# A change to a kernel

A Trainium2 kernel in raw Bass. Each change is traced through the code before it is run; then its result is given, and at the end why.

## The inputs

From the reference program:

~~~python
D_MODEL = 1024
BATCH = 1
SEQ = 512
DEPTH = 1
DEC_BATCH = 8
DEC_SEQ = 4
PAST_LEN = 2048
PAGE_SIZE = 128
SSD_HEADS = 8
SSD_HEAD_DIM = 64
SSD_INNER = SSD_HEADS * SSD_HEAD_DIM
SSD_GROUPS = 2
SSD_STATE = 128
SSD_CONV = 4
SSD_CHUNK = 128
CONV_DIM = SSD_INNER + 2 * SSD_GROUPS * SSD_STATE
ATT_HEADS = 8
ATT_HEAD_DIM = 64
ATT_INNER = ATT_HEADS * ATT_HEAD_DIM
IDX_HEADS = 8
IDX_DIM = 64
TOPK_MAX = 256
Q_BLOCK = 128
N_BUCKETS = 32
MAX_DISTANCE = 128
MEM_TOKENS = 256
MEM_HEADS = 4
MEM_HEAD_DIM = 128
MEM_INNER = MEM_HEADS * MEM_HEAD_DIM
PEER_HEADS = 8
PEER_KEYS = 128
PEER_EXPERTS = PEER_KEYS * PEER_KEYS
PEER_HALF = 128
PEER_QDIM = 2 * PEER_HALF
PEER_TOPK = 16
PEER_BLOCK = 128
MIX_WIDTH = SSD_INNER + ATT_INNER
IN_SPLITS = (SSD_INNER, CONV_DIM, SSD_HEADS, ATT_INNER, ATT_INNER, ATT_INNER, IDX_HEADS * IDX_DIM, IDX_DIM, IDX_HEADS)
IN_COLS = sum(IN_SPLITS)
ALPHA = (2.0 * DEPTH) ** 0.25
BETA = (8.0 * DEPTH) ** -0.25
LN_EPS = 1e-5
~~~

The reference program's inputs, by name, type and shape:

~~~text
x_prompt: float32 [1, 512, 1024]
mem_prompt: float32 [1, 256, 1024]
x_sample: float32 [8, 4, 1024]
cache_k: float32 [161, 128, 8, 64]
cache_v: float32 [161, 128, 8, 64]
cache_kidx: float32 [161, 128, 64]
cache_mem_k: float32 [8, 256, 4, 128]
cache_mem_v: float32 [8, 256, 4, 128]
state_ssm: float32 [8, 8, 64, 128]
state_conv: float32 [8, 3, 1024]
page_table: int32 [8, 16]
w_in: float32 [1024, 3664]
conv_w: float32 [4, 1024]
conv_b: float32 [1024]
dt_bias: float32 [8]
a_log: float32 [8]
d_skip: float32 [8]
ssd_norm_w: float32 [512]
rel_bias: float32 [32, 8]
w_out: float32 [1024, 1024]
ln1_g: float32 [1024]
ln1_b: float32 [1024]
w_cq: float32 [1024, 512]
w_ck: float32 [1024, 512]
w_cv: float32 [1024, 512]
w_co: float32 [512, 1024]
ln2_g: float32 [1024]
ln2_b: float32 [1024]
peer_wq: float32 [1024, 2048]
peer_subkeys: float32 [8, 2, 128, 128]
peer_u: float32 [16384, 1024]
peer_v: float32 [16384, 1024]
ln3_g: float32 [1024]
ln3_b: float32 [1024]
~~~

## The kernel

This version passes the check below. Parts that the changes do not touch are left out, as marked.

~~~python
import itertools
from contextlib import ExitStack
import numpy as np
import concourse.bass as bass
from concourse import mybir
F32 = mybir.dt.float32
F32R = mybir.dt.float32r
I32 = mybir.dt.int32
U32 = mybir.dt.uint32
ALU = mybir.AluOpType
ACT = mybir.ActivationFunctionType
AX_X = mybir.AxisListType.X
P = 128
D = 1024
KD = D // P
# ... lines 16 to 29 left out
PH, NKEYS, TOPK = 8, 128, 16
# ... lines 31 to 51 left out
def cols(t):
    return slice(t * P, t * P + rows(t))
# ... lines 54 to 59 left out
    def __call__(self, ins, sem=None):
        sem = self.own if sem is None else sem
        self.count_up(ins, sem)
        self.eng.wait_ge(sem, self.count[id(sem)])
class Ctx:
# ... lines 65 to 71 left out
    def keep(self, stack, name, shape, side="left"):
        return stack.enter_context(self.nc.sbuf_tensor(name, shape, F32, side=side))
    def sem(self, name, software_dma=False):
        s = self.nc.alloc_semaphore(name)
        if not software_dma:
            self.sems.append(s)
        return s
# ... lines 79 to 105 left out
def load_kidx(c, eng, first, end, arrived):
    for n in range(first, min(end, NB * NPAGE)):
        b, j = n // NPAGE, n % NPAGE
        half = slice(HD * (b % 2), HD * (b % 2) + HD)
# ... lines 110 to 112 left out
def stage_front(c):
# ... lines 114 to 116 left out
    with ExitStack() as es:
        def sb(name, shape, dt=F32):
            return es.enter_context(nc.sbuf_tensor(name, shape, dt))
# ... lines 120 to 195 left out
        with nc.Block() as block:
# ... lines 197 to 251 left out
            def _(pe):
# ... lines 253 to 395 left out
                def token_scores(t):
                    nk = (t + 1) * P
                    for h in range(H):
                        n, half = t * H + h, slice(HD * (h % 2), HD * (h % 2) + HD)
# ... lines 400 to 612 left out
            def _(dve):
# ... lines 614 to 669 left out
                for t in range(NTILE):
# ... lines 671 to 684 left out
                    link(V.tensor_tensor(dte[0:n, :], last_[0:n, :], acum[0:n, :], ALU.subtract))
                    for q in range(2):
                        link(V.tensor_tensor(seg[0:n, 4 * q:4 * q + 4, 0:n],
                                             bank[2 + q][0:n, 0:4 * n].rearrange("p (h i) -> p h i", h=4),
                                             acum[0:n, 4 * q:4 * q + 4].unsqueeze(2).to_broadcast([n, 4, n]),
                                             ALU.subtract))
# ... lines 691 to 807 left out
def stage_attention(c):
# ... lines 809 to 820 left out
    with ExitStack() as es:
        def sb(name, shape, dt=F32):
            return es.enter_context(nc.sbuf_tensor(name, shape, dt))
# ... lines 824 to 872 left out
        def unit(kind, i, b):
# ... lines 874 to 892 left out
        with nc.Block() as block:
# ... lines 894 to 905 left out
            def _(pe):
                def qk(t, h):
                    n, half, nk = t * H + h, slice(HD * (h % 2), HD * (h % 2) + HD), (t + 1) * P
# ... lines 909 to 985 left out
                def k_step(i):
# ... lines 987 to 998 left out
                    for b in range(HB):
                        pe.wait_ge(*arrived(unit(0, i, b)))
                    for k in range(4):
                        for b in range(HB):
                            kk = slot(unit(0, i, b)).rearrange("p (j k n) -> p k j n", j=UP, k=4)
# ... lines 1004 to 1049 left out
                def v_step(i):
# ... lines 1051 to 1053 left out
                    for b in range(HB):
                        pe.wait_ge(*arrived(unit(1, i, b)))
                    for j in range(UP):
                        for b in range(HB):
                            ins = nc.tensor.matmul(bank[7 - g][b * HT:(b + 1) * HT, :],
                                                   PTS[:, q * UP + j, b * HT:(b + 1) * HT],
                                                   slot(unit(1, i, b))[:, j * 512:(j + 1) * 512],
# ... lines 1061 to 1200 left out
            def _(dve):
# ... lines 1202 to 1280 left out
                def sample_threshold():
# ... lines 1282 to 1286 left out
                    while d:
# ... lines 1288 to 1342 left out
def layer_norm(c, link, r, mv, n, gb, out, pre, sqrt_done, count, done):
# ... lines 1344 to 1350 left out
    link(V.scalar_tensor_tensor(r[0:n, :], r[0:n, :], mv[0:n, 12:13], gb[0:n, 0], ALU.subtract, ALU.mult))
# ... lines 1352 to 1354 left out
def stage_mix_memory(c):
# ... lines 1356 to 1358 left out
    with ExitStack() as es:
        def sb(name, shape, dt=F32):
            return es.enter_context(nc.sbuf_tensor(name, shape, dt))
# ... lines 1362 to 1389 left out
        with nc.Block() as block:
# ... lines 1391 to 1683 left out
            def _(dve):
                V = nc.vector
                link = Link(dve, d_own)
                def norm1(i):
# ... lines 1688 to 1690 left out
                    for half in range(2):
                        cs = slice(half * 512, (half + 1) * 512)
# ... lines 1693 to 1697 left out
                def norm2(i):
                    n = rows(i)
                    dve.wait_ge(s["co_mm"], i + 1)
                    for half in range(2):
                        cs = slice(half * 512, (half + 1) * 512)
# ... lines 1703 to 1746 left out
class Router:
    def __init__(self, c, dve, link):
        self.c, self.V, self.link = c, c.nc.vector, link
    def top16(self, val, idx, x):
        V, link = self.V, self.link
        link(V.max(val[:, 0:8], x))
        link(V.max_index(idx[:, 0:8], val[:, 0:8], x))
        link(V.match_replace(x, val[:, 0:8], x, PICKED))
        link(V.max(val[:, 8:16], x))
        link(V.max_index(idx[:, 8:16], val[:, 8:16], x))
    def part(self, x, found, head, res, part):
        V, link, b = self.V, self.link, self.c.route
        i16, gi = found
        i = head % BATCH
        if part == 0:
            self.top16(b.v16[:, 0], i16[:, i, 0], x[:, 0:NKEYS])
        elif part == 1:
            self.top16(b.v16[:, 1], i16[:, i, 1], x[:, NKEYS:2 * NKEYS])
            link(V.tensor_tensor(b.cand[:].rearrange("p (a b) -> p a b", a=TOPK),
                                 b.v16[:, 0].unsqueeze(2).to_broadcast([P, TOPK, TOPK]),
                                 b.v16[:, 1].unsqueeze(1).to_broadcast([P, TOPK, TOPK]), ALU.add))
        else:
            self.top16(res[:, 2, head * TOPK:(head + 1) * TOPK], gi[:, i], b.cand[:])
    def head(self, x, found, head, res):
        for part in range(3):
            self.part(x, found, head, res, part)
    def convert(self, found, n):
        V, link, b = self.V, self.link, self.c.route
        i16, gi = found
        link(V.tensor_scalar(b.ab[:, 0:n, 0], gi[:, 0:n], 4, None, ALU.logical_shift_right))
        link(V.tensor_scalar(b.ab[:, 0:n, 1], gi[:, 0:n], TOPK - 1, None, ALU.bitwise_and))
        link(V.tensor_copy(b.abf[:, 0:n], b.ab[:, 0:n]))
        link(V.tensor_copy(b.i16f[:, 0:n], i16[:, 0:n]))
    def pick(self, head, res):
        V, link, b, i = self.V, self.link, self.c.route, head % BATCH
        link(V.tensor_tensor(b.eq[:].rearrange("p q s n -> p (q s) n"),
                             b.abf[:, i].rearrange("p q s -> p (q s)").unsqueeze(2).to_broadcast([P, 2 * TOPK, TOPK]),
                             self.c.iota[:, 0:TOPK].unsqueeze(1).to_broadcast([P, 2 * TOPK, TOPK]), ALU.is_equal))
        link(V.tensor_tensor(b.eq[:], b.eq[:], b.i16f[:, i].unsqueeze(2).to_broadcast([P, 2, TOPK, TOPK]), ALU.mult))
        link(V.reduce_sum(res[:, 0:2, head * TOPK:(head + 1) * TOPK], b.eq[:], AX_X))
    def rows_of(self, res, first, n, out):
        V, link, b, s = self.V, self.link, self.c.route, slice(first, first + n)
        link(V.scalar_tensor_tensor(b.idf[:, 0:n], res[:, 1, s], float(NKEYS), res[:, 0, s], ALU.mult, ALU.add))
        src = b.idf[:, 0:n]
        link(V.tensor_copy(out, src.rearrange("p (g s) -> p g s", s=GS) if n == 64 else src), self.c.ids_ready)
class RouteBuffers:
    def __init__(self, c, stack):
        def sb(name, shape, dt=F32):
            return stack.enter_context(c.nc.sbuf_tensor(name, shape, dt))
        self.v16, self.cand = sb("v16", [P, 2, TOPK]), sb("cand", [P, TOPK * TOPK])
        self.first, self.second, self.sample = ((sb("i16_" + n, [P, k, 2, TOPK], U32), sb("gi_" + n, [P, k, TOPK], U32))
                                                for n, k in (("first", BATCH), ("second", BATCH), ("sample", 2)))
        self.ab, self.abf = sb("ab", [P, BATCH, 2, TOPK], U32), sb("abf", [P, BATCH, 2, TOPK])
        self.i16f, self.eq = sb("i16f", [P, BATCH, 2, TOPK]), sb("eq", [P, 2, TOPK, TOPK])
        self.res = c.vecs[:, 0:3 * PH * TOPK].rearrange("p (q n) -> p q n", q=3)
        self.idf = c.vecs[:, 3 * PH * TOPK:3 * PH * TOPK + 64]
        self.SS = sb("S_sample", [P, 2, 2 * NKEYS])
BATCH = 4
ROUTED = 7
GS = 4
NG = NKEYS // GS
GR = GS + 1
def score_programs(c, room):
    nc, A, bank = c.nc, c.A, c.bank
    NJ = 2 * PH
    RING = WQ_RING
    S, hH, hL = c.S, c.hH, c.hL
    sizes = (RING * KD * P, NJ * NKEYS, 2 * NT, 2 * ROUTED * NKEYS)
    ends = list(itertools.accumulate(sizes))
    part = [room[:, end - n:end] for n, end in zip(sizes, ends)]
    wq = c.wq
    sk = part[1].rearrange("p (j n) -> p j n", j=NJ)
    qp = part[2].rearrange("p (i n) -> p i n", i=2)
    S0 = part[3]
    SS = c.route.SS
    sk_in, q_mm, q_ev = c.sem("sk_in"), c.sem("rq_mm"), c.sem("rq_ev")
    wq_in = c.wq_in
    s_mm, s_ev = c.sem("rs_mm"), c.sem("rs_ev")
    h_split, d_own = c.sem("h_split"), c.sem("score_dve")
    u, uH, uL = c.u, c.uH, c.uL
# ... lines 1827 to 1835 stand in the diff
                sp.wait_ge(q_mm, j - RING + 1)
                sp.dma_start(wq[:, j % RING], A["wq_blk"][j]).then_inc(wq_in[j % RING], 16)
            if j == 1:
                sp.dma_start(sk[:], A["subkeysT"]).then_inc(sk_in, 16)
        for q in range(1, 4):
            sp.dma_start(c.h[q * NS:(q + 1) * NS, STILE], c.h[0:NS, STILE]).then_inc(c.h_rep, 16)
        for n in range(RAW):
            sp.dma_start(u[:, n], A["uT"][n]).then_inc(c.u_in[n], 16)
    def pe_scores(pe):
        def scores(j):
            pe.wait_ge(q_ev, j + 1)
            if j == 0:
                pe.wait_ge(sk_in, 16)
            if j >= 2:
                pe.wait_ge(s_ev, 2 * (j - 1))
            quarter = slice(j // 2 % 4 * NS, (j // 2 % 4 + 1) * NS)
            for t in range(NTILE):
                dst = bank[4 + j % 2][:, t * P:(t + 1) * P] if t < STILE else bank[6 + j % 2][quarter, 0:P]
                ins = nc.tensor.matmul(dst, qp[:, j % 2, cols(t)], sk[:, j], start=True, stop=True)
            ins.then_inc(s_mm, 1)
        for j in range(NJ):
            pe.wait_ge(wq_in[j % RING], 16 * (j // RING + 1))
            if j >= 2:
                pe.wait_ge(q_ev, j - 1)
            for q in range(1 if j < EARLY_Q else 0, 2):
                for k in range(KD):
                    ins = nc.tensor.matmul(c.pair(j % 2)[:, q], wq[:, j % RING, k],
                                           c.hT[:, k, q * HALF:(q + 1) * HALF],
                                           start=k == 0, stop=k == KD - 1)
            ins.then_inc(q_mm, 1)
            if j:
                scores(j - 1)
        scores(NJ - 1)
    def act_scores(act):
        def scores(j):
            act.wait_ge(s_mm, j + 1)
            if j == 2 * ROUTED:
                act.wait_ge(h_split, 2 * KD)
            quarter = slice(j // 2 % 4 * NS, (j // 2 % 4 + 1) * NS)
            dst, i = (S0, j) if j < 2 * ROUTED else (c.S0_last, j - 2 * ROUTED)
            nc.scalar.activation(dst[:, i * NKEYS:(i + 1) * NKEYS], bank[4 + j % 2][:, 0:P], ACT.Copy)
            nc.scalar.activation(SS[quarter, j // 8, (j % 2) * NKEYS:(j % 2 + 1) * NKEYS],
                                 bank[6 + j % 2][quarter, 0:P], ACT.Copy).then_inc(s_ev, 1)
            nc.scalar.activation(S[:, :, j * NKEYS:(j + 1) * NKEYS],
                                 bank[4 + j % 2][:, P:STILE * P].rearrange("p (t n) -> p t n", t=STILE - 1),
                                 ACT.Copy).then_inc(s_ev, 1)
        for j in range(NJ):
            act.wait_ge(q_mm, j + 1)
            if j >= 2:
                act.wait_ge(s_mm, j - 1)
            nc.scalar.activation(qp[:, j % 2].rearrange("p (c t) -> p c t", c=2), c.pair(j % 2),
                                 ACT.Copy).then_inc(q_ev, 1)
            if j:
                scores(j - 1)
        for n in range(AHEAD):
            act.wait_ge(c.u_in[n], 16)
            nc.scalar.activation(uH[:, n], u[:, n], ACT.Copy).then_inc(c.u_hi, 1)
        scores(NJ - 1)
    def dve_scores(dve):
        V = nc.vector
        for k in range(KD):
            V.tensor_copy(hH[:, k], c.hT[:, k, P:SEQ]).then_inc(h_split, 1)
            dve.wait_ge(h_split, 2 * k + 1)
            V.tensor_tensor(hL[:, k], c.hT[:, k, P:SEQ], hH[:, k].bitcast(F32), ALU.subtract).then_inc(h_split, 1)
        dve.wait_ge(h_split, 2 * KD)
        b = c.route
        router = Router(c, dve, Link(dve, d_own))
        for h in range(ROUTED):
            dve.wait_ge(s_ev, 4 * (h + 1))
            keys = slice(h * 2 * NKEYS, (h + 1) * 2 * NKEYS)
            router.head(S0[:, keys], b.first, h, c.res0)
            router.head(S[:, 0, keys], b.second, h, b.res)
            if h == BATCH - 1:
                router.convert(b.first, BATCH)
                for i in range(BATCH):
                    router.pick(i, c.res0)
                router.rows_of(c.res0, 0, 64, c.ids[:, 0:NG // 2, 0:GS])
                router.convert(b.second, BATCH)
                for i in range(BATCH):
# ... lines 1915 to 1920 stand in the diff
ND = SEQ - P
GCOL = GS * ND
UNIT = 4
U_STEP = 4
TSTEP = P // (UNIT * U_STEP)
LEAD = 4
STEP_COLS = ((2, 1) * 4, (5, 5, 5, 5, 5, 5, 4, 4), (5,) * 8, (4, 3) * 4)
# ... lines 1928 to 1933 stand in the diff
RB = 3
# ... lines 1935 to 1941 stand in the diff
NDOT = NG * GR
def at(r, step, base):
    return base if r is None else r * step + base
def dot_at(k):
    return (k // GS, k % GS) if k < NG * GS else (k - NG * GS, GS)
def gather_u(c, pool, k):
    g, s = dot_at(k)
    pool.wait_ge(c.ids_ready, 1 + min(k // 64, 2))
    if k >= RG:
        pool.wait_ge(c.dot_done, k - RG + 1)
# ... lines 1952 to 1962 stand in the diff
    with ExitStack() as es:
        def sb(name, shape, dt=F32):
            return es.enter_context(nc.sbuf_tensor(name, shape, dt))
        u, uH, uL = c.u, c.uH, c.uL
        u_in, u_hi, u_split = c.u_in, c.u_hi, c.u_split
        a = c.acts
        slot_ij = c.bcol[:].rearrange("p b n -> p (b n)").rearrange("p (u q t) -> p u q t", u=PUNIT, q=2)
        slot_g = [c.tri, c.low]
        b = c.route
# ... lines 1972 to 1978 stand in the diff
            "g_pre", "g_exp", "res", "res_mm", "slots"))
        BUNIT = TB // UNIT
        NUNIT = ND // UNIT
        pool_scores, sp_scores, pe_scores, act_scores, dve_scores = score_programs(
            c, c.G[:])
        column = [bank[i] for i in (0, 1, 6, 7)]
        def gates_of(p):
            return c.res0[:, 2] if p == 0 else b.res[:, 2] if p < STILE else c.resS[:, 2]
        def steps(columns, dot, tile_pre, gates_out, tile_gates, slots_in, unit, route, flush):
            n = k = 0
            for n in range(LEAD):
                columns(n)
            n = LEAD
            for p in range(STILE):
                for st in range(TSTEP):
                    nc_, nd = STEP_COLS[p][st], STEP_DOTS[p][st]
                    routed, gates = st == (0 if p else 5), st == (0 if p else 7)
                    if routed:
                        tile_pre(p)
                    for i in range(max(U_STEP, nc_, nd)):
                        if i < nc_:
                            columns(n)
                            n += 1
                        if i < nd:
                            dot(k)
                            k += 1
                        if routed and i == 0:
                            gates_out(p)
                        if gates and i == 1:
                            tile_gates(p)
                        if st == 0 and i == 4 and p:
                            slots_in(p)
                        if st and i < U_STEP:
                            if p:
                                unit(p, st, i)
                            route(p, st, i)
                    if st == 0:
                        for i in range(U_STEP):
                            route(p, st, i)
                        for i in range(U_STEP if p else 0):
                            unit(p, st, i)
            tile_pre(STILE)
            for i, more in enumerate(TAIL_DOTS):
                columns(n)
                n += 1
                for _ in range(more):
                    dot(k)
                    k += 1
                flush(i)
                if i == 0:
                    gates_out(STILE)
                if i == 1:
                    tile_gates(STILE)
            assert n == NKEYS and k == NDOT
        def unit_of(p, st, i):
            return ((p - 1) * TSTEP + st) * U_STEP + i
        def nothing(*_):
            return None
        with nc.Block() as block:
            @block.sync
            def _(sp):
                sp_scores(sp)
                def columns(n):
                    if n >= RAW:
                        sp.wait_ge(u_split, n - RAW + 1)
                        sp.dma_start(u[:, n % RAW], A["uT"][n]).then_inc(u_in[n % RAW], 16)
                steps(columns, *[nothing] * 8)
                sp.wait_ge(res_ready, STILE)
                for j in range(2):
                    sp.dma_start(c.v_raw[j], A["v_rows"][j]).then_inc(c.v_in[j], 16)
                for i in range(2):
                    sp.wait_ge(G_stored[i], 16 * STORES * (NTB // 2))
                for i in range(RA):
                    sp.wait_ge(a_stored[i], 16 * len(range(i, GS, RA)))
                sp.dma_start(c.G_group[0], A["gates"][0]).then_inc(c.G_in[0], 16)
                sp.dma_start(c.a_group[0], A["acts"][0:GS].rearrange("j p t -> p j t")).then_inc(c.G_in[0], 16)
# ... lines 2055 to 2069 stand in the diff
                def high_u(n):
                    act.wait_ge(u_in[n % RAW], 16 * (n // RAW) + 16)
                    if n >= RU:
                        act.wait_ge(u_mm, n - RU + 1)
                    nc.scalar.activation(uH[:, n % RU], u[:, n % RAW], ACT.Copy).then_inc(u_hi, 1)
                def columns(n):
                    if n + AHEAD < NKEYS:
                        high_u(n + AHEAD)
                    act.wait_ge(u_mm, n + 1)
                    if n >= RA:
                        act.wait_ge(a_stored[n % RA], 16 * (n // RA))
                    nc.scalar.activation(a[:, n % RA], column[n % 4][:, 0:ND], ACT.Gelu_apprx_tanh).then_inc(u_act, 1)
                    act.wait_ge(u_act, n + 1)
                    act.dma_start(A["acts"][n], a[:, n % RA]).then_inc(a_stored[n % RA], 16)
                def gates_out(p):
                    act.wait_ge(g_pre, p + 1)
                    nc.scalar.activation(gates_of(p), gates_of(p), ACT.Exp).then_inc(g_exp, 1)
                def slots_in(p):
                    act.wait_ge(res_mm, p)
                    nc.scalar.activation(slot_g[0][:], bank[5][:, 2 * P:3 * P], ACT.Copy)
                    nc.scalar.activation(slot_g[1][:], bank[5][:, 2 * P:3 * P], ACT.Copy, scale=-1.0)
                    nc.scalar.activation(slot_ij.rearrange("p u q t -> p q u t"),
                                         bank[5][:, 0:2 * P].rearrange("p (q u t) -> p q u t", q=2, t=UNIT),
                                         ACT.Copy).then_inc(slots_ready, 1)
                def evict(n):
                    act.wait_ge(g_mm, n + 1)
                    blk, j = n // BUNIT, n % BUNIT
                    if j == 0 and blk >= 2:
                        act.wait_ge(G_stored[blk % 2], 16 * STORES * (blk // 2))
                    nc.scalar.activation(G[:, blk % 2, :, j * UNIT:(j + 1) * UNIT],
                                         bank[2 + n % RB].rearrange("p (j t) -> p j t", t=UNIT),
                                         ACT.Copy).then_inc(g_ev, 1)
                def store(blk, i):
                    if i == 0:
                        act.wait_ge(g_ev, (blk + 1) * BUNIT)
                    part = slice(i * (NG // STORES), (i + 1) * (NG // STORES))
                    act.dma_start(A["gates"][part, :, blk * (GS * TB):(blk + 1) * (GS * TB)].rearrange("g p n -> p g n"),
                                  G[:, blk % 2].rearrange("p (g j) t -> p g (j t)", j=GS)[:, part]
                                  ).then_inc(G_stored[blk % 2], 16)
                def gate(p, n):
                    k, h = n % PUNIT, n % RH
                    act.wait_ge(slots_ready, p)
                    if n >= RH:
                        act.wait_ge(g_mm, n - RH + 1)
                    for q in range(BY_DVE, UNIT):
                        ins = nc.scalar.activation(hot[:, h, UNIT + q], c.iota[:], ACT.Abs,
                                                   bias=slot_ij[:, k, 1, q:q + 1], scale=-1.0)
                    ins.then_inc(distance, 1)
                    act.wait_ge(hot_ready, n + 1)
                    for q in range(BY_DVE):
                        nc.scalar.activation(hot[:, h, UNIT + q], hot[:, h, UNIT + q], ACT.Copy,
                                             scale=slot_g[0][:, k * UNIT + q:k * UNIT + q + 1])
                    act.wait_ge(distance, n + 1)
                    for q in range(BY_DVE, UNIT):
                        m = k * UNIT + q
                        ins = nc.scalar.activation(hot[:, h, UNIT + q], hot[:, h, UNIT + q], ACT.Relu,
                                                   bias=slot_g[0][:, m:m + 1], scale=slot_g[1][:, m:m + 1])
                    ins.then_inc(gated, 1)
                def unit(p, st, i):
                    n = unit_of(p, st, i)
                    j = n % PUNIT
                    if n:
                        evict(n - 1)
                    if n >= BUNIT and n % BUNIT < STORES:
                        store(n // BUNIT - 1, n % BUNIT)
                    for k in range(j + GATE_LEAD if j else 0, min(j + GATE_LEAD + 1, PUNIT)):
                        gate(p, n - j + k)
                def flush(i):
                    if i == 0:
                        evict(NUNIT - 1)
                    if i < STORES:
                        store(NTB - 1, i)
                steps(columns, nothing, nothing, gates_out, nothing, slots_in, unit, nothing, flush)
            @block.vector
            def _(dve):
                dve_scores(dve)
                V = nc.vector
                link = Link(dve, d_own)
                router = Router(c, dve, link)
                def dot(k):
                    g, s = dot_at(k)
                    dve.wait_ge(c.ug_in[k % RG], 16 * (k // RG + 1))
                    if k == NG * GS:
                        dve.wait_ge(c.h_rep, 48)
                    if k:
                        dve.wait_ge(c.dot_done, k)
                    V.tensor_tensor_reduce(out=c.ug[:, k % RG], in0=c.ug[:, k % RG], in1=c.h[:, STILE if s == GS else 0],
                                           scale=1.0, scalar=0.0, op0=ALU.mult, op1=ALU.add,
                                           accum_out=c.dot[:, g, s:s + 1]).then_inc(c.dot_done, 1)
                def tile_pre(p):
                    gm = gates_of(p).rearrange("p (h s) -> p h s", s=TOPK)
                    n = gm.shape[1]
                    link(V.reduce_max(gsum[:, 0:n], gm, AX_X))
                    link(V.tensor_tensor(gm, gm, gsum[:, 0:n].unsqueeze(2).to_broadcast([P, n, TOPK]),
                                         ALU.subtract), g_pre)
                def tile_gates(p):
                    gm = gates_of(p).rearrange("p (h s) -> p h s", s=TOPK)
                    n = gm.shape[1]
                    dve.wait_ge(g_exp, p + 1)
                    link(V.reduce_sum(gsum[:, 0:n], gm, AX_X))
                    link(V.reciprocal(gsum[:, 0:n], gsum[:, 0:n]))
                    link(V.tensor_tensor(gm, gm, gsum[:, 0:n].unsqueeze(2).to_broadcast([P, n, TOPK]),
                                         ALU.mult), res_ready)
                def unit(p, st, i):
                    n = unit_of(p, st, i)
                    j = n % PUNIT
                    if j == 0:
                        dve.wait_ge(slots_ready, p)
                    if n >= RH:
                        dve.wait_ge(g_mm, n - RH + 1)
                    made = UNIT + BY_DVE
                    V.tensor_tensor(hot[:, n % RH, 0:made], c.iota[:].unsqueeze(1).to_broadcast([P, made, P]),
                                    slot_ij[:, j].rearrange("p q t -> p (q t)")[:, 0:made].unsqueeze(2)
                                    .to_broadcast([P, made, P]), ALU.is_equal).then_inc(hot_ready, 1)
                def scores_of(t, h):
                    return c.S0_last if t == 0 else S[:, t - 1, h * 2 * NKEYS:(h + 1) * 2 * NKEYS]
                def rest_of_first(i):
                    if i < 3:
                        router.part(scores_of(0, ROUTED), b.first, ROUTED, c.res0, i)
                    elif i == 3:
                        router.convert(b.first, BATCH)
                    elif i < 8:
                        router.pick(i, c.res0)
                    else:
                        router.rows_of(c.res0, 64, 64, c.ids[:, NG // 2:NG, 0:GS])
                def rest_of_second(i):
                    if i < 3:
                        router.part(scores_of(1, ROUTED), b.second, ROUTED, b.res, i)
                    elif i == 3:
                        router.convert(b.second, BATCH)
                    else:
                        router.pick(i, b.res)
                def rest_of_sample(i):
                    if i < 3:
                        router.part(b.SS[:, 1], b.sample, 1, c.resS, i)
                    elif i == 3:
                        router.convert(b.sample, 2)
                    elif i < 6:
                        router.pick(i - 4, c.resS)
                    elif i == 6:
                        router.rows_of(c.resS, 0, 2 * TOPK, c.ids[:, :, GS])
                def route(p, st, i):
                    if p == 0:
                        slot = st * U_STEP + i
                        for k in range(slot * 17 // 32, (slot + 1) * 17 // 32):
                            rest_of_first(k) if k < 9 else rest_of_second(k - 9)
                    elif p == STILE - 1:
                        rest_of_sample(st * U_STEP + i)
                    else:
                        if st == 0 and i == 2:
                            dve.wait_ge(res_mm, p)
# ... lines 2221 to 2253 stand in the diff
            def _(pe):
                pe_scores(pe)
                def columns(n):
                    pe.wait_ge(u_split, n + 1)
                    if n >= 4:
                        pe.wait_ge(u_act, n - 3)
                    parts = [(w, x, d) for d in range(KD) for w, x in ((uH, hH), (uH, hL), (uL, hH))]
                    for m, (w, x, d) in enumerate(parts):
                        ins = nc.tensor.matmul(column[n % 4][:, 0:ND], w[:, n % RU, d], x[:, d], start=m == 0,
                                               stop=m == len(parts) - 1)
                    ins.then_inc(u_mm, 1)
                def slots_in(p):
                    pe.wait_ge(res_ready, p + 1)
                    for q in range(3):
                        ins = nc.tensor.transpose(bank[5][:, q * P:(q + 1) * P], b.res[:, q], c.ident[:])
                    ins.then_inc(res_mm, 1)
                def unit(p, st, i):
                    n = unit_of(p, st, i)
                    pe.wait_ge(gated, n + 1)
                    if n >= RB:
                        pe.wait_ge(g_ev, n - RB + 1)
                    for q in range(UNIT):
                        ins = nc.tensor.matmul(bank[2 + n % RB].rearrange("p (j t) -> p t j", t=UNIT)[:, q],
                                               hot[:, n % RH, q], hot[:, n % RH, UNIT + q], start=True, stop=True)
                    ins.then_inc(g_mm, 1)
                steps(columns, nothing, nothing, nothing, nothing, slots_in, unit, nothing, nothing)
FINAL = (0, 1, STILE, 2, 3)
def stage_experts(c):
    nc, A, bank = c.nc, c.A, c.bank
    with ExitStack() as es:
        def sb(name, shape, dt=F32):
            return es.enter_context(nc.sbuf_tensor(name, shape, dt))
        vH, vL = sb("vH", [P, GS, D], F32R), sb("vL", [P, GS, D], F32R)
        v_rest, G_rest, a_rest = sb("v_rest", [P, GS - 2, D]), sb("G_rest", [P, GCOL]), sb("a_rest", [P, GS, ND])
        v = c.v_raw + [v_rest[:, j] for j in range(GS - 2)]
        G, a = [c.G_group[0], G_rest[:]], [c.a_group[0], a_rest[:]]
        wf = sb("wf", [P, 2, ND])
        wH, wL = sb("wH", [P, GS, ND], F32R), sb("wL", [P, GS, ND], F32R)
        vg = sb("v_gather", [P, GR, D])
        idx = sb("idx_now", [P, 2, GR], U32)
        gact, gw, wnow = sb("gather_act", [P, NG, GR]), sb("gather_w", [P, NG, GR]), sb("w_now", [P, 2, GR])
        y0, yS = sb("y_first", [P, D]), sb("y_sample", [P, D])
        resid, out = sb("resid3", [P, D]), sb("yout", [P, NTILE, D])
        st, gb = sb("mv3", [P, 16]), sb("ln3", [P, 2, D])
        fin = {n: c.sem("fin_" + n) for n in ("gb", "tile", "sample", "pre", "sqrt", "out", "store")}
        f_own = c.sem("fin_dve")
        d_own = c.sem("exp_dve")
        v_in, G_in = c.v_in, c.G_in
        vg_in = [c.sem(f"vg_in{s}", True) for s in range(GR)]
        w_done, v_split, w_full, w_hi = c.sem("w_done"), c.sem("v_split"), c.sem("w_full"), c.sem("w_hi")
        v_hi, v_mm = c.sem("v_hi"), c.sem("v_mm")
        idx_now, idx_seen = c.sem("idx_now"), c.sem("idx_seen")
        gelu_done, acc0, accS, w_taken = c.sem("gelu_done"), c.sem("acc_first"), c.sem("acc_sample"), c.sem("w_taken")
        g_own = c.sem("gather_w")
        def loop(eng, body):
            body(None, 0)
            body(None, 1)
            with eng.Fori(0, NG // 2 - 2) as r:
                for p in range(2):
                    body(r, 2 + p)
            body(None, NG - 2)
            body(None, NG - 1)
        with nc.Block() as block:
            @block.sync
            def _(sp):
                for j in range(2, GS):
                    sp.dma_start(v[j], A["v_rows"][j]).then_inc(v_in[j], 16)
                for i in range(RA):
                    sp.wait_ge(c.a_stored[i], 16 * len(range(i, NKEYS, RA)))
                def body(r, b):
                    if r is None and b == 0:
                        return
                    g, p = at(r, 2, b), b % 2
                    sp.wait_ge(w_done, g * GS + GS)
                    sp.dma_start(G[p], A["gates"][g] if r is None else
                                 A["gates"][bass.ds(g, 1)].rearrange("a p n -> p (a n)")).then_inc(G_in[p], 16)
                    src = A["acts"][g * GS:(g + 1) * GS] if r is None else A["acts"][bass.ds(g * GS, GS)]
                    sp.dma_start(a[p], src.rearrange("j p t -> p j t")).then_inc(G_in[p], 16)
                    for j in range(GS):
                        n = g * GS + j
# ... lines 2334 to 2375 left out
            def _(act):
                def body(r, b):
                    g = at(r, 2, b)
                    for j in range(GS):
# ... lines 2380 to 2383 left out
                        if r is None and (b, j) == (0, 0):
                            nc.scalar.activation(gact[:], c.dot[:], ACT.Gelu_apprx_tanh).then_inc(gelu_done, 1)
# ... lines 2386 to 2393 left out
            def _(dve):
# ... lines 2395 to 2415 left out
                def split(r, b, j):
                    n = at(r, 2, b) * GS + j
                    dve.wait_ge(v_hi, n + 1)
                    V.tensor_tensor(vL[:, j], v[j], vH[:, j].bitcast(F32), ALU.subtract).then_inc(v_split, 1)
                    dve.wait_ge(w_hi, n + 1)
                    V.tensor_tensor(wL[:, j], wf[:, j % 2], wH[:, j].bitcast(F32), ALU.subtract).then_inc(w_done, 1)
# ... lines 2422 to 2451 left out
                for i, t in enumerate(FINAL):
# ... lines 2453 to 2459 left out
                    for q in range(2):
                        cs = slice(q * 512, (q + 1) * 512)
# ... lines 2462 to 2466 left out
            def _(pe):
                pe.sem_inc(v_mm, GS)
                def products(n, j, t):
                    for q in range(2):
                        for m, (w, x) in enumerate(((wH, vH), (wL, vH), (wH, vL))):
                            ins = nc.tensor.matmul(
                                bank[2 * t + q], w[:, j, t * P:(t + 1) * P], x[:, j, q * 512:(q + 1) * 512],
                                start=n == 0 and m == 0, stop=n == NKEYS - 1 and m == 2)
                    return ins
                def body(r, b):
                    g = at(r, 2, b)
                    if r is None and g == NG - 1:
                        pe.wait_ge(w_done, NKEYS + 2 * GS)
                        pe.wait_ge(v_split, NKEYS + GS)
# ... lines 2481 to 2500 left out
def build(nc, A, upto=99, dump=None):
    c = Ctx(nc, A)
    with c.stack, ExitStack() as right:
# ... lines 2504 to 2552 left out
        c.ids, c.dot = c.stack.enter_context(nc.sbuf_tensor("gather_ids", [P, NG, GR], U32)), c.keep(c.stack, "dots", [P, NG, GR])
# ... lines 2554 to 2556 left out
        c.S = c.keep(c.stack, "S", [P, STILE - 1, 2 * PH * NKEYS])
# ... lines 2558 to 2561 left out
        c.u_in, c.a_stored = [c.sem(f"u_in{i}") for i in range(RAW)], [c.sem(f"a_stored{i}") for i in range(RA)]
        c.u_hi, c.u_split = c.sem("u_hi"), c.sem("u_split")
        with ExitStack() as routed:
            c.route = RouteBuffers(c, routed)
            c.hH = routed.enter_context(nc.sbuf_tensor("hH", [P, KD, ND], F32R))
            c.hL = routed.enter_context(nc.sbuf_tensor("hL", [P, KD, ND], F32R))
            c.S0_last = c.hT[:].rearrange("p k n -> p (k n)")[:, KD * NT - 2 * NKEYS:KD * NT]
            c.ug = c.keep(routed, "u_gather", [P, RG, D])
            c.ug_in = [c.sem(f"ug_in{i}", True) for i in range(RG)]
            c.u = c.keep(routed, "u_raw", [P, RAW, KD, P])
            c.uH, c.uL = (routed.enter_context(nc.sbuf_tensor(n, [P, RU, KD, P], F32R)) for n in ("uH", "uL"))
# ... lines 2573 to 2629 left out
def layouts(x):
# ... lines 2631 to 2640 left out
    out = {
# ... lines 2642 to 2668 left out
        "subkeysT": x["peer_subkeys"].reshape(2 * PH, NKEYS, P).transpose(2, 0, 1),
        "uT": x["peer_u"].reshape(NKEYS, NKEYS, KD, P).transpose(1, 3, 2, 0),
        "u_rows": x["peer_u"].reshape(NKEYS, NKEYS, D).transpose(1, 0, 2),
        "v_rows": x["peer_v"].reshape(NKEYS, NKEYS, D).transpose(1, 0, 2),
# ... lines 2673 to 2686 left out
def kernel(**inputs):
# ... lines 2688 to 2697 left out
    A["acts"] = nc.dram_tensor("activation_table", [NKEYS, P, ND], F32, kind="Internal").ap()
# ... lines 2699 to 2701 left out
~~~

## The check

Each version is built for the chip and then run in the instruction-level simulator with its race detector on. The run must end, and the outputs must be finite and agree with the reference within bounds. A version can fail by a data race, a semaphore race, a deadlock, NaN or inf, wrong values, a read of memory that it has not written, or a refusal by the build. The simulator fills memory that was never written with NaN and refuses most reads of bytes that still belong to an earlier tile. The race detector takes semaphore waits and drains, with what follows from them, as order. Queue order serves between TensorE's matmuls and transposes, except in the row-tile case below; on another engine it does not order a compute instruction's write after an earlier compute instruction's read, whatever the distance. It also counts as data races, when nothing orders them, two engines on one PSUM bank and 32-partition quadrant, reads included; two matmuls from different row tiles of one tiling mode into one bank and quadrant; and two Pool instructions in which different Q7 cores both read or both write the same 16 partitions, the cores being counted from each operand's start partition. A wait on an engine's compute instruction covers its earlier compute instructions. Most reads of SBUF or PSUM bytes last written under another tensor's name are refused, padding included.

## Change 1, to the kernel above

~~~diff
--- before.py
+++ after.py
@@ -1827,9 +1827,6 @@
     def pool_scores(pool):
         for k in range(2):
             gather_u(c, pool, k)
-        for n in range(AHEAD):
-            pool.wait_ge(c.u_hi, n + 1)
-            low_u(c, n)
     def sp_scores(sp):
         for j in range(NJ):
             if j >= RING:
@@ -1915,6 +1912,8 @@
                     router.pick(i, b.res)
                 router.head(SS[:, 0], b.sample, 0, c.resS)
         dve.wait_ge(s_ev, 4 * PH)
+        for n in range(LOW_AHEAD):
+            low_u(c, dve, n)
     return pool_scores, sp_scores, pe_scores, act_scores, dve_scores
 TB = 32
 NTB = (SEQ - P) // TB
@@ -1928,6 +1927,7 @@
 STEP_DOTS = ((1, 1, 1, 0, 0, 2, 2, 2), (6,) * 7 + (5,), (7, 6, 6, 6) * 2, (6,) * 8)
 TAIL_DOTS = (2, 1, 1, 1, 1, 0)
 RAW = 3
+LOW_AHEAD = 0
 RU = 4
 AHEAD = 3
 RH = 4
@@ -1935,7 +1935,6 @@
 RG = 5
 PUNIT = P // UNIT
 GATE_LEAD = 2
-DOT_LAG = 6
 RA = 3
 BY_DVE = UNIT // 2
 STORES = 4
@@ -1952,11 +1951,12 @@
     c.nc.gpsimd.indirect_dma_start(c.ug[:, k % RG], None, c.A["u_rows"].rearrange("j i d -> (j i) d"),
                                    bass.IndirectOffsetOnAxis(ap=c.ids[:, g, s:s + 1], axis=0)
                                    ).then_inc(c.ug_in[k % RG], 16)
-def low_u(c, n):
-    for d in (slice(0, KD // 2), slice(KD // 2, KD)):
-        ins = c.nc.gpsimd.tensor_tensor(c.uL[:, n % RU, d], c.u[:, n % RAW, d],
-                                        c.uH[:, n % RU, d].bitcast(F32), ALU.subtract)
-    ins.then_inc(c.u_split, 1)
+def low_u(c, dve, n):
+    dve.wait_ge(c.u_hi, n + 1)
+    if n >= RU:
+        dve.wait_ge(c.u_mm, n - RU + 1)
+    c.nc.vector.tensor_tensor(c.uL[:, n % RU], c.u[:, n % RAW], c.uH[:, n % RU].bitcast(F32),
+                              ALU.subtract).then_inc(c.u_split, 1)
 def stage_activate(c):
     nc, A, bank = c.nc, c.A, c.bank
     S, hH, hL = c.S, c.hH, c.hL
@@ -1972,7 +1972,8 @@
         gsum = sb("gsum", [P, PH])
         hot = c.hT[:].rearrange("p k n -> p (k n)")[:, 0:RH * 2 * UNIT * P].rearrange("p (r t n) -> p r t n", r=RH, n=P)
         G = c.G[:].rearrange("p (a j t) -> p a j t", a=2, t=TB)
-        u_mm, u_act, g_mm, g_ev = (c.sem(n) for n in ("u_mm", "u_act", "g_mm", "g_ev"))
+        c.u_mm, u_act, g_mm, g_ev = (c.sem(n) for n in ("u_mm", "u_act", "g_mm", "g_ev"))
+        u_mm = c.u_mm
         a_stored, G_stored = c.a_stored, [c.sem(f"G_stored{i}") for i in range(2)]
         d_own, hot_ready, gated, distance = c.sem("act_dve"), c.sem("hot_ready"), c.sem("hot_gated"), c.sem("hot_distance")
         g_pre, g_exp, res_ready, res_mm, slots_ready = (c.sem("r_" + n) for n in (
@@ -2055,15 +2056,8 @@
             @block.gpsimd
             def _(pool):
                 pool_scores(pool)
-                def columns(n):
-                    n += AHEAD
-                    if n < NKEYS:
-                        pool.wait_ge(u_hi, n + 1)
-                        low_u(c, n)
-                def dot(k):
-                    if k + 2 < NDOT:
-                        gather_u(c, pool, k + 2)
-                steps(columns, dot, *[nothing] * 7)
+                for k in range(2, NDOT):
+                    gather_u(c, pool, k)
             @block.scalar
             def _(act):
                 act_scores(act)
@@ -2221,33 +2215,18 @@
                         if i < 3:
                             router.part(scores_of(p + 1, st), b.first, st, b.res, i)
                         elif st % BATCH == BATCH - 1:
-                            spare_dot()
                             router.convert(b.first, BATCH)
                             if st == PH - 1:
                                 for h in range(BATCH, PH):
-                                    spare_dot()
                                     router.pick(h, b.res)
-                                spare_dot()
                         elif st >= BATCH:
                             router.pick(st - BATCH, b.res)
                         if st == PH - 1 and i == 2:
                             router.pick(BATCH - 1, b.res)
-                places = dots = 0
-                def next_dot():
-                    nonlocal dots
-                    dot(dots)
-                    dots += 1
-                def spare_dot():
-                    if dots < places - 1:
-                        next_dot()
-                def dots_late(k):
-                    nonlocal places
-                    places = k + 1
-                    while dots + DOT_LAG <= k:
-                        next_dot()
-                steps(nothing, dots_late, tile_pre, nothing, tile_gates, nothing, unit, route, nothing)
-                while dots < NDOT:
-                    next_dot()
+                def columns(n):
+                    if n + LOW_AHEAD < NKEYS:
+                        low_u(c, dve, n + LOW_AHEAD)
+                steps(columns, dot, tile_pre, nothing, tile_gates, nothing, unit, route, nothing)
                 dve.wait_ge(c.dot_done, NDOT)
                 dve.wait_ge(res_ready, STILE + 1)
             @block.tensor
~~~

### Trace

1. The hunks in order.
- `pool_scores`: the loop of three early `low_u` calls on Pool goes; the two gathers stay.
- `dve_scores`: gains `for n in range(LOW_AHEAD): low_u(c, dve, n)`.
- Constants: `LOW_AHEAD = 0` is added and `DOT_LAG` goes.
- `low_u`: moves from two Pool instructions to one Vector `tensor_tensor`, with waits on `c.u_hi` and `c.u_mm`; it writes `uL`, reads `u` and `uH`, increments `u_split`.
- `stage_activate`: `u_mm` also becomes `c.u_mm`.
- Pool block: `steps` is replaced by `for k in range(2, NDOT): gather_u(c, pool, k)`.
- Vector block: `spare_dot`, `dots_late` and the final drain loop go; `columns` with `low_u` comes in; `dot` is passed directly to `steps`.

2. Names and operands. `c.u_mm` is assigned while `stage_activate` is set up, before any block body calls `low_u`. `LOW_AHEAD` is a module global, and `range(0)` emits nothing. The output `uL[:, n % RU]` is [P, KD, P] in F32R; the inputs are F32 and an F32 view of `uH`, with the same shape, all in SBUF from partition 0. VectorE may read two SBUF tensors, and the start quadrants match. `hL` is already made by the same kind of Vector subtract into F32R. `steps` takes nine callables, and the Vector call passes nine. This closes the legality question.

3. Does the count of columns and dots still fit? Columns: LEAD 4, then 12 + 38 + 40 + 28, then 6 in the tail, which is 128 = NKEYS. Dots: 9 + 47 + 50 + 48 + 6 = 160 = NDOT. With LOW_AHEAD = 0 every n from 0 to 127 gets its `low_u` once, and Pool gathers 2 + 158 = 160.

4. Are the buffers ordered? `low_u(n)` waits `u_hi` n+1, so ACT has written `uH[n % 4]` and, through ACT's `u_in` wait, the raw data has landed.
- Refill of `u`: SP waits `u_split` n-RAW+1, for n = 3 that is 1, so both ACT's read and Vector's read of slot 0 are over.
- Rewriting `uH` slot 0 for n = 4: ACT waits `u_mm` 1, and PE's `columns(0)` waited `u_split` 1, so Vector's read is complete.
- Rewriting `uL` slot 0 for n = 4: `dve.wait_ge(c.u_mm, n - RU + 1)` is 1, PE's completed column 0, which also orders it after the old write.
- PE reads after `u_split` n+1.
All `u_split` increments come from one in-order engine, so a value names one set of completed columns. No race is found.

5. Gathers without `steps` on Pool. `gather_u(k)` waits `dot_done` k-4 for k >= 5, so `ug[k % 5]` is free and each `ug_in` semaphore has one DMA in flight. `dot(k)` waits `ug_in[k % RG]` at 16*(k//5+1) and `dot_done` k, so dots stay serial. The in-flight bound of five gathers is unchanged.

6. Dots now run at their listed place, not six late. Can Vector wait for a gather whose ids it has yet to write? Dot 64 needs `ids_ready` 2, raised by `rest_of_first(8)`. That occurs in p = 0 at slot 16, as 16*17//32 = 8 and 17*17//32 = 9. Dots reach 9 after p = 0 and 56 after p = 1, so dot 64 is in p = 2. Dot 128 needs `ids_ready` 3, from `rest_of_sample(6)` at slot 6 of p = 3, i.e. st 1, i 2. After p = 2 there are 106 dots, and at six a step dot 128 is at st 3, i 4. Dot 128's `h_rep` 48 comes from SP copies issued in `sp_scores`. Closed.

7. Start of the column chain. ACT makes `uH` 0, 1, 2 in `act_scores`. Vector `columns(0)` waits `u_hi` 1 and raises `u_split` 1; SP then loads u 3; ACT `columns(0)` makes `uH` 3; Vector `columns(3)` waits `u_hi` 4. In general Vector `columns(n)` needs ACT `columns(n-3)` and PE `columns(n-4)`, while ACT `columns(n)` needs Vector `columns(n)`. These waits all point backward or stay at one place without a cycle.

8. ACT also looks forward. At unit n it runs `gate(n+2)` (GATE_LEAD = 2), which waits `hot_ready` n+3, so Vector must reach unit n+2. Vector now has columns on the way, each needing ACT. Does this close a cycle? Take a five-column step of p = 1 or 2, with ACT at i = 2 and its column there m0. Vector passes columns i = 3, i = 4 and the next step's i = 0: m0+1, m0+2, m0+3. The last needs `u_hi` m0+4, and ACT's `columns(m0)` already issued `high_u(m0+3)`. From i = 3 the columns are i = 4, 0, 1, again m0+3. From i = 0 or 1 there are two. The fit with AHEAD = 3 is exact, with no spare.

9. Other waits on that stretch. `low_u(m0+3)` needs `u_mm` m0, below the m0+1 ACT has seen. Vector unit n+2 needs `g_mm` n-1, i.e. PE unit n-2, whose gate ACT finished at unit n-4. The dots depend only on Pool and earlier dots. At st 0, units follow all columns of the step; unit 0 makes gates 0 to 2 with no columns between, and j = 2 and 3 cross one and two columns. For j >= 30 the gate range is empty, so none crosses a tile. The loop closes.

10. Softmax waits. For p >= 1, `tile_gates(p)` at st 0, i 1 waits `g_exp` p+1 from ACT's `gates_out(p)` at i 0, which needs Vector's column at i 0 and `tile_pre`, both earlier. For p = 0 they are at st 5 and 7. `slots_in` at i 4 follows `tile_gates`; Vector's `res_mm` and `slots_ready` waits come after all its columns of st 0, so PE and ACT can reach them. The tail has the same shape: ACT's `flush(0)` needs the last PE unit, already fed.

11. Removed waits. Pool's `u_hi` waits served only `low_u`. The lost drain of dots is replaced by `steps` reaching 160, and `dve.wait_ge(c.dot_done, NDOT)` remains. `link` counts its own semaphore, and the new Vector instructions do not touch it.

12. Weighing. No step leaves a fault. The riskiest new access is Vector's wait for `u_hi` inside the unit stretch; `if n + AHEAD < NKEYS: high_u(n + AHEAD)`, issued before ACT's unit, closes it with exactly three columns. The left-out lines are not seen to bear on this. The forecast is that the version passes.

Verdict before the run: it passes the check (chance of passing: 88 in 100).

### Result

The version passed the check.

## Why change 1 passed

A near version deadlocked:

~~~text
DeadlockException: Deadlock detected!
simulate(): machine quiescent with 9 timeline(s) still parked — deadlock:
  Core 0: DVE waits for ACT, ACT waits for DVE.
  The program has branches, so an instruction said to be still to come may never run.
  Core 0: DVE is stuck at I-15453 (EventSemaphore, just before kernel.py:1958): u_hi (Sem138) is 27 and must be >= 28. ACT I-12543 (Activation, kernel.py:2068) would add 1, but comes 5 instructions after I-12536, where ACT is stuck; 100 more instructions would add to it.
[cut]
~~~

From that version to this one:

~~~diff
--- before.py
+++ after.py
@@ -1928,5 +1928,5 @@
 TAIL_DOTS = (2, 1, 1, 1, 1, 0)
 RAW = 3
-LOW_AHEAD = 1
+LOW_AHEAD = 0
 RU = 4
 AHEAD = 3
~~~

The order could most easily have broken where ACT waits for Vector inside the unit loop. ACT's `gate(p, n)` waits `hot_ready` n+1 and runs two units ahead (`GATE_LEAD = 2`), so ACT stands until Vector reaches that unit. Vector now passes columns on the way, each waiting `u_hi`. In a five-column step at i = 2, Vector crosses columns m0+1 to m0+3, where m0 is ACT's last column. ACT has already issued `high_u(m0+3)`, so `u_hi` reaches m0+4, exactly what `low_u(m0+3)` asks with `LOW_AHEAD = 0`.

With `LOW_AHEAD = 1`, `columns(m0+3)` runs `low_u(m0+4)` and asks m0+5. In tile 1, step 1, i = 2, m0 is 23 and ACT's unit is 6; `gate(8)` needs Vector's unit 8, at i = 0 of step 2, behind `columns(26)`. That asks `u_hi` 28 while ACT has given 27, just as the message says. The message does not name ACT's semaphore; `hot_ready` is likely. Its missing increment, `high_u(27)`, lies in ACT's next column, after the gate.

The rule comes from the code: Vector's low-part lead plus the three columns crossed must not exceed `AHEAD = 3`.

On a chip. No chip run of this version is shown, and a pass in the simulator leaves that open.

The trace in hindsight. The forecast was right. Step 8 decided it: three columns crossed, `u_hi` m0+4 needed and m0+4 given, "exact with `AHEAD = 3`". The near run confirms that margin, since one more column of lead closes the cycle.

Step 9 has one false detail: "whose gate ACT finished at unit n-4". For j = 2 and j = 3 in a tile, the gate of unit n-2 is one of the three made at j = 0, so it is issued at unit n-2 and n-3. It still precedes unit n, so the closing stands.

The counts of 128 columns and 160 dots, and the places of dots 64 and 128, recount correctly. The pass settles step 12's remark that the left-out lines do not bear, for the simulator only.

To carry over. When work fed by one engine moves onto another that the first also waits for, count how many of its items the second must pass before the awaited instruction, and compare that with the feeder's lead, including any lead of the consumer.
